# A change to a kernel

A Trainium2 kernel in raw Bass. Each change is traced through the code before it is run; then its result is given, and at the end why.

## The inputs

From the reference program:

~~~python
D_MODEL = 1024
BATCH = 1
SEQ = 1024
DEPTH = 1
DEC_BATCH = 8
DEC_SEQ = 4
PAST_LEN = 1024
PAGE_SIZE = 128
MLA_HEADS = 8
MLA_NOPE = 64
MLA_ROPE = 32
MLA_V = 64
MLA_Q_LORA = 256
MLA_KV_LORA = 128
MLA_SCALE = (MLA_NOPE + MLA_ROPE) ** -0.5
Q_BLOCK = 128
RET_HEADS = 4
RET_DK = 128
RET_DV = 128
RET_CHUNK = 128
N_EXPERTS = 64
N_GROUPS = 8
TOPK_GROUPS = 4
TOP_K = 6
EXPERT_FF = 256
SHARED_FF = 256
ROUTED_SCALE = 2.5
MOE_BLOCK = 128
ROPE_BASE = 10000.0
LN_EPS = 1e-5
RMS_EPS = 1e-6
DEEPNORM_ALPHA = (2 * DEPTH) ** 0.25
DEEPNORM_BETA = (8 * DEPTH) ** -0.25
IN_SPLITS = (MLA_Q_LORA, MLA_KV_LORA, MLA_ROPE, RET_HEADS * RET_DK, RET_HEADS * RET_DK,
             RET_HEADS * RET_DV, RET_HEADS * RET_DV, D_MODEL, D_MODEL)
IN_WIDTH = sum(IN_SPLITS)
kernel_name = 'hybrid_mla_retention_moe_deepnorm_step'
~~~

The reference program's inputs, by name, type and shape:

~~~text
x_prompt: float32 [1, 1024, 1024]
x_sample: float32 [8, 4, 1024]
cache_ckv: float32 [80, 128, 128]
cache_krope: float32 [80, 128, 32]
state_ret: float32 [8, 4, 128, 128]
page_table: int32 [8, 8]
w_in: float32 [1024, 4512]
q_norm_g: float32 [256]
w_q_up: float32 [256, 768]
kv_norm_g: float32 [128]
w_uk: float32 [128, 512]
w_uv: float32 [128, 512]
ret_gn_g: float32 [512]
w_mla_o: float32 [512, 1024]
w_ret_o: float32 [512, 1024]
w_out: float32 [1024, 1024]
ln1_g: float32 [1024]
ln1_b: float32 [1024]
w_router: float32 [1024, 64]
router_bias: float32 [64]
w_exp_gate: float32 [64, 1024, 256]
w_exp_up: float32 [64, 1024, 256]
w_exp_down: float32 [64, 256, 1024]
w_sh_gate: float32 [1024, 256]
w_sh_up: float32 [1024, 256]
w_sh_down: float32 [256, 1024]
ln2_g: float32 [1024]
ln2_b: float32 [1024]
~~~

## The kernel

This version passes the check below. Parts that the changes do not touch are left out, as marked.

~~~python
from contextlib import ExitStack
import concourse.bass as bass
from concourse import mybir
ALU = mybir.AluOpType
ACT = mybir.ActivationFunctionType
F32 = mybir.dt.float32
F32R = mybir.dt.float32r
I32 = mybir.dt.int32
U32 = mybir.dt.uint32
AX = mybir.AxisListType
P = 128
D = 1024
KD = D // P
NT = 9
TOK = NT * P
IN_W = 4512
GATE_W = 2560
CW = 244
NCHUNK = (IN_W - GATE_W) // CW
XT = 1056
TC = XT // 3
QL, KVL, ROPE, NOPE, VD, HEADS = 256, 128, 32, 64, 64, 8
# ... lines 23 to 33 left out
RMS_EPS, LN_EPS = 1e-6, 1e-5
# ... lines 35 to 42 left out
def project(nc, passed, x_hi, x_lo, gw_sb, gw_in, gates, rot, rot_in, a_rot, ident, id_in, a_ident, xT, w_in, w_gate, proj):
    with ExitStack() as ctx:
        sb = lambda n, s, d=F32: ctx.enter_context(nc.sbuf_tensor(n, s, d))
        sem = lambda n: ctx.enter_context(nc.semaphore(n))
# ... lines 47 to 79 left out
        pv = proj.rearrange("(t p) n -> p t n", p=P)
        @block.sync
        def _(sp):
# ... lines 83 to 94 left out
            with sp.Fori(0, NCHUNK // 2 - 1) as r:
                for c in range(2):
                    split, by_dve, by_act = sp.snap(r * 4 + (2 * c + 2)), sp.snap(r * 8 + (4 + 4 * c)), sp.snap(r * 8 + (4 + 4 * c))
# ... lines 98 to 178 left out
        def _(dve):
# ... lines 180 to 197 left out
            def body(r, last=False):
                def between(j):
# ... lines 200 to 205 left out
                    elif j in (6, 10) and last:
                        n = (j - 6) // 4
                        dve.wait_ge(gw_rounded, n + 1)
                        v.tensor_tensor(gw_lo[:, n], gw_sb[:, n], gw_hi[:, n].bitcast(F32), ALU.subtract).then_inc(gw_split, 1)
# ... lines 210 to 214 left out
        def _(act):
            s_ = nc.scalar
            def round_weights(c, n_in):
                act.wait_ge(w_in_sem[c], n_in)
                act.sem_inc(passed, 1)
                for h in range(2):
                    s_.copy(w_hi[:, c, h * H:(h + 1) * H], w_sb[:, c, h * H:(h + 1) * H]).then_inc(w_rounded, 1)
            def rounded(t):
# ... lines 223 to 225 left out
                s_.copy(x_hi[:, :, rows(t)], x_sb[:, :, rows(t)]).then_inc(x_rounded, 1)
# ... lines 227 to 237 left out
            def body(r, last=False):
                def between(j):
# ... lines 240 to 245 left out
                    elif j in (5, 7) and last:
                        n = (j - 5) // 2
                        act.wait_ge(gw_in[n], 16)
                        s_.copy(gw_hi[:, n], gw_sb[:, n]).then_inc(gw_rounded, 1)
                evac(act, s_.copy, 1, free_by_act, act_out, r, between)
            with act.Fori(0, NCHUNK // 2 - 1) as r:
# ... lines 252 to 264 stand in the diff
        qT = sb("qT", [P, HEADS, XT])
        kT = sb("kT", [P, HEADS, S])
        sums = sb("sums", [P, HEADS, 8])
        rinv = sb("rinv", [P, HEADS, 8])
# ... lines 269 to 278 left out
        st_s = sb("st_s", [P, 2, 8])
        s_new = sb("s_new", [P, NS])
        olat_n = sb("olat_n", [P, KVL])
        olat = sb("olat", [P, HEADS, DB, DQ])
# ... lines 283 to 291 stand in the diff
        page_kvT, page_kv = page_both[:, :, :, 0:P], page_both[:, :, :, P:2 * P]
        page_krT = pages[:, 8192:9216]
        cqT = pages[:, 0:2 * XT].rearrange("p (k t) -> p k t", k=2)
        cos4 = pages[:, 2112:2112 + XT]
        sin4 = pages[:, 3168:3168 + XT]
        w_q = pages[:, 4224:6272].rearrange("p (k b n) -> p k b n", k=2, b=8)
        w_uk = pages[:, 6272:6784]
        wukT = pages[0:NOPE, 6784:7808].rearrange("p (h n) -> p h n", h=HEADS)
        v_all = mixT[:, 0:4, :].rearrange("p k t -> p (k t)")[:, 0:8 * HEADS * VD].rearrange("p (t n) -> p t n", t=8)
# ... lines 301 to 311 stand in the diff
        block = ctx.enter_context(nc.Block())
        pv = proj.rearrange("(t p) n -> p t n", p=P)
        PARTS = ((0, 512), (512, 512), (S, NS))
        CONSTS = 3
# ... lines 316 to 326 left out
        after = lambda m: first[m] + n_groups(m)
# ... lines 328 to 350 left out
            if is_s(m) and g == 2:
                return pT[0:NS, b, 0:P]
            return pT[:, b, 0:n * P].rearrange("p (b n) -> p b n", n=P)
        @block.sync
# ... lines 355 to 363 stand in the diff
            sp.dma_start(wukT, a["w_ukT_h"].rearrange("h p n -> p h n")).then_inc(w_in_s, 16)
            sp.dma_start(mask[:], a["causal"]).then_inc(const_in, 16)
            sp.dma_start(smask[:], a["causal_s"]).then_inc(const_in, 16)
            sp.dma_start(ptab[:], a["page_table"].rearrange("(o b) j -> o (b j)", o=1)).then_inc(ptab_in, 16)
            sp.wait_ge(ptab_in, 16)
# ... lines 369 to 376 left out
            def load_pages(g):
                for s in range(GS):
                    for j in range(8):
                        n = (g * GS + s) * 8 + j
                        one = page_of(g, s, j)
                        if n == 0:
                            sp.wait_ge(r_mul, 12)
                            sp.sem_inc(passed, 1)
                            sp.wait_ge(n_ok, 24)
                            sp.sem_inc(passed, 1)
                            sp.wait_ge(ql_mm, 1)
                            sp.sem_inc(passed, 1)
                        if g and s == 0 and j == 0:
                            sp.wait_ge(s_done, at_s[0] + 1)
                            sp.sem_inc(passed, 1)
                            sp.wait_ge(sv_done, 1)
                            sp.sem_inc(passed, 1)
# ... lines 394 to 398 left out
            r_raw, w_raw, sg, r_in, w_in, sg_in = nxt
            sp.wait_ge(s_done, at_s[1] + 1)
            sp.wait_ge(sv_done, 2)
            for j in range(2):
                sp.dma_start(w_raw[:, j], a["w_mix"][j]).then_inc(w_in[j], 16)
            for k in range(4):
                sp.dma_start(r_raw[:, k], retT[k * P:(k + 1) * P, :]).then_inc(r_in, 16)
            for s in range(2):
                sp.dma_start(sg[:, s], gateT[D * s:D * s + P, :]).then_inc(sg_in, 16)
# ... lines 408 to 419 stand in the diff
            pool.wait_ge(bd_clear, 1)
            pool.wait_ge(qrs_ok, 1)
            for b in range(DB):
# ... lines 423 to 427 left out
            for n, m in enumerate(ends):
# ... lines 429 to 432 left out
                g.tensor_copy(rb[:], rinv[:, 2 * p:2 * p + 2, 4 * c:4 * c + 4].rearrange("p r j -> p j r").unsqueeze(3).broadcast_to([P, 4, 2, VD])).then_inc(rb_ok, 1)
        @block.vector
        def _(dve):
            v = nc.vector
            for u in range(8):
# ... lines 438 to 448 stand in the diff
            def turned_parts(x):
                c, r = x // 2, x % 2
                at = slice(c * TC, (c + 1) * TC)
                dve.wait_ge(r_ok, 4 * max(x - 1, 0))
                if x == 0:
                    dve.wait_ge(w_in_s, 64)
# ... lines 455 to 476 left out
            def softmax_max(m):
                dve.wait_ge(s_done, m + 1)
                if is_s(m):
# ... lines 480 to 482 left out
                    v.tensor_reduce(col(0), slot(m, S), AX.X, ALU.max, negate=True).then_inc(smax, 1)
                    dve.wait_ge(smax, 4 * g + 2)
                    v.tensor_reduce(col(1), s_new[:], AX.X, ALU.max, negate=True).then_inc(smax, 1)
# ... lines 486 to 494 left out
                v.tensor_tensor(own, own, mask[:].unsqueeze(1).broadcast_to([P, h, P]), ALU.add).then_inc(masked, 1)
                dve.wait_ge(masked, tiles_to(m) + 1)
                dve.wait_ge(exp_done, max(m - 1, 0))
                v.tensor_reduce(nmax[:, m % 2, 0:h], s[:, :, 0:(i + 1) * P], AX.X, ALU.max, negate=True).then_inc(max_done, 1)
# ... lines 499 to 507 left out
            def normalise(m):
# ... lines 509 to 511 left out
                v.tensor_tensor(oT[:, p, 512 * c:512 * (c + 1)], pO[:, c, :], rec[:], ALU.mult).then_inc(o_ok, 1)
# ... lines 513 to 522 left out
            dve.wait_ge(const_in, 16 * CONSTS)
# ... lines 524 to 545 left out
            for r in range(2):
                v.tensor_copy(oT[VD * r:VD * (r + 1), :, S:XT], pO[0:64, 0, 0:HEADS * NS].rearrange("p (k r n) -> p k r n", r=2, n=NS)[:, :, r, :]).then_inc(os_ok, 1)
        @block.scalar
        def _(act):
            s_ = nc.scalar
            for g, (lo, w) in enumerate(PARTS):
                act.wait_ge(kv_T, g + 1)
                s_.copy(ckvT[:, lo:lo + w], bank(g)[:, 0:w]).then_inc(ckvT_ok, 1)
            for g, (lo, w) in enumerate(PARTS):
# ... lines 555 to 564 stand in the diff
                s_.copy(kT[0:64, 2 * p, c * 512:(c + 1) * 512], bank((6 + u) % 8)[0:64]).then_inc(k_act, 1)
            for t in range(0, 8, 2):
                act.wait_ge(v_mm, t + 1)
                s_.copy(v_all[:, t, :], bank((14 + t) % 8)).then_inc(v_act, 1)
            act.wait_ge(const_in, 16 * CONSTS)
# ... lines 570 to 581 left out
            def expo(m):
# ... lines 583 to 585 left out
                if is_s(m):
                    g = ITEMS[m][1]
                    s_.activation(prob[:, m % 2, 0:S], slot(m, S), ACT.Exp, bias=st_s[:, g, 2:3], accum_out=st_s[:, g, 3:4])
                    s_.activation(prob[:, m % 2, S:], s_new[:], ACT.Exp, bias=st_s[:, g, 2:3], accum_out=st_s[:, g, 4:5]).then_inc(exp_done, 1)
                    return
                heads, i = ITEMS[m]
                for r, h in enumerate(heads):
                    at = slice(512 * r, 512 * r + (i + 1) * P)
                    ins = s_.activation(prob[:, m % 2, at], slot(m, S)[:, at], ACT.Exp, bias=nmax[:, m % 2, r:r + 1], accum_out=sums[:, h, i:i + 1])
# ... lines 595 to 620 left out
        def _(pe):
            t_ = nc.tensor
            def turn(u, src, rows, part, done):
                lo = 4 * part
                for t in range(lo, min(lo + 4, NT)):
                    n = P if t < 8 else NS
                    mm = t_.transpose(bank(u % 8)[0:rows, (t - lo) * P:(t - lo) * P + n], src(t)[0:n], ident[0:n, 0:n])
                mm.then_inc(done, 1)
            for g in range(3):
                turn(g, lambda t: ckv[:, t, :], P, g, kv_T)
            for g in range(3):
                turn(3 + g, lambda t: krp[:, t, :], 96, g, kr_T)
            pe.wait_ge(w_kv_in, 32)
            pe.wait_ge(ckvT_ok, 3)
            for u in range(8):
                p, c = u // 2, u % 2
                if u >= 5:
                    pe.wait_ge(krT_ok, u - 4 if u < 8 else 3)
                t_.matmul(bank((6 + u) % 8), w_uk[:, p * P:(p + 1) * P], ckvT[:, c * 512:(c + 1) * 512], start=True, stop=True).then_inc(k_mm, 1)
            for t in range(8):
# ... lines 641 to 647 stand in the diff
                turn(22 + u, lambda t: cq[:, t, (u // 3) * P:(u // 3 + 1) * P], P, u % 3, cq_T)
            pe.wait_ge(v_act, 4)
            pe.wait_ge(v_dve, 4)
            pe.wait_ge(cqT_ok, 6)
            pe.wait_ge(w_in_s, 64)
# ... lines 653 to 669 left out
            pe.wait_ge(kr_spread, 1)
# ... lines 671 to 728 left out
            def spread(m):
# ... lines 730 to 732 left out
                for j in range(4):
                    mm = t_.transpose(pT[:, gi % 2, j * P:(j + 1) * P], rb[:, j].rearrange("p r d -> p (r d)"), ident[:])
                mm.then_inc(pt_done, 1)
            def sample_values(g):
                evacuated(at_s[g])
                pe.wait_ge(smax, 4 * g + 1)
                for j in range(9):
                    for b in range(GS):
# ... lines 741 to 743 left out
                        else:
                            mm = t_.matmul(out, pTs_new[:, 32 * b:32 * b + 32], ckv[0:NS, 8, :], start=False, stop=True)
                mm.then_inc(sv_done, 1)
            def sample_turn(g):
                pe.wait_ge(on_ok, g + 1)
                t_.transpose(pO[:, 1, 384:512], olat_n[:], ident[:]).then_inc(ot_done, 1)
# ... lines 750 to 767 left out
                mm = t_.matmul(pO[0:64, 0, h * NS:(h + 1) * NS], wuv[:, h * VD:(h + 1) * VD], olat[:, h].rearrange("p b q -> p (b q)"), start=True, stop=True)
            mm.then_inc(os_done, 1)
def retention(nc, passed, x_hi, x_lo, gw_sb, gw_in, first, rot, rot_in, ident, id_in, ckv, krp, a, proj, retT, gateT, out_ret_p, out_ret_s, out_ckv_p, out_ckv_s, out_kr_p, out_kr_s):
    with ExitStack() as ctx:
        sb = lambda n, s, d=F32: ctx.enter_context(nc.sbuf_tensor("r_" + n, s, d))
        sem = lambda n: nc.alloc_semaphore("r_" + n)
        HR = 4
        lat_kr = sb("lat_kr", [P, NT, ROPE])
# ... lines 776 to 783 stand in the diff
        qdec = sb("qdec", [P, TOK])
# ... lines 785 to 792 stand in the diff
        kds = sb("kds", [NS, DB, P])
        qT = sb("qT", [P, TOK])
        kT = sb("kT", [P, TOK])
        qd = sb("qd", [P, TOK])
# ... lines 797 to 804 left out
        mhalf = sb("mhalf", [P, NT])
# ... lines 806 to 808 left out
        gng = sb("gng", [P, HR])
        gw_hi, gw_lo, gate_ps, gw_rounded, gw_split, g_mm = first
        g_out = sb("g_out", [P, 2, XT])
        srg = sb("srg", [P, 2, XT])
        rT = sb("rT", [P, XT])
        ps = [ctx.enter_context(nc.psum_tensor(f"r_ps{i}", [P, 512], F32)) for i in range(6)] + gate_ps
# ... lines 815 to 824 stand in the diff
        CH = 5
        UNITS = 3 * CH
        NCH = HR * CH
        @block.sync
        def _(sp):
# ... lines 830 to 835 left out
            def gate_weights(n):
                sp.wait_ge(gw_rounded, n - 1)
                sp.wait_ge(gw_split, n - 1)
                sp.dma_start(gw_sb[:, n % 2], a["w_gate"][n]).then_inc(gw_in[n % 2], 16)
            def raw(i, h):
                x, ready = ((raw_q, rq_in), (raw_k, rk_in), (raw_v, rv_in))[i]
                at = R0 + 512 * i + P * h
                sp.dma_start(x[:], pv[:, :, at:at + P]).then_inc(ready, 16)
# ... lines 844 to 852 left out
            def turned_out(h):
                sp.wait_ge(r_ev, 3 * h + 3)
                sp.dma_start(retT[h * P:(h + 1) * P, :], rT[:]).then_inc(r_out, 16)
            for h in range(HR):
                for i in range(2, CH):
# ... lines 858 to 860 left out
                        turned_out(h - 1)
                    if h == 0 and i == 3:
                        sp.dma_start(gng[:], a["ret_gn_gT"]).then_inc(gng_in, 16)
                        sp.dma_start(ckv, pv[:, :, QL:QL + KVL]).then_inc(lat_in, 16)
# ... lines 865 to 870 stand in the diff
                        sp.wait_ge(k_rot, 6 * h + 6)
                        raw(1, h + 1)
                if h + 1 < HR:
                    gate_weights(CH * (h + 1))
                stores(h)
                if h == 2:
                    sp.wait_ge(ckv_ok, 1)
                    sp.dma_start(out_ckv_p.rearrange("(t p) c -> p t c", p=P), ckv[:, 0:8, :]).then_inc(lat_out, 16)
                    sp.dma_start(out_ckv_s, ckv[0:NS, 8, :]).then_inc(lat_out, 16)
                    sp.wait_ge(kr_ok, 2)
                    sp.dma_start(out_kr_p.rearrange("(t p) c -> p t c", p=P), krp[:, 0:8, NOPE:]).then_inc(lat_out, 16)
                    sp.dma_start(out_kr_s, krp[0:NS, 8, NOPE:]).then_inc(lat_out, 16)
                if h + 1 < HR:
# ... lines 884 to 889 left out
            turned_out(HR - 1)
            sp.wait_ge(state_out, 32 * HR)
            sp.wait_ge(r_out, 16 * HR)
            sp.wait_ge(lat_out, 64)
        @block.gpsimd
        def _(pool):
            g = nc.gpsimd
            g.memset(mhalf[:], -0.5).then_inc(pl, 1)
            g.memset(on[:, 8, :], 0.0).then_inc(pl, 1)
            g.memset(mv[:], 1.0).then_inc(pl, 1)
            g.memset(krp, 0.0).then_inc(pl, 1)
            g.memset(qd_s[:], 0.0).then_inc(pl, 1)
            pool.wait_ge(rot_in, 16)
            pool.wait_ge(pl, 5)
            cos, sin = rot[:, 0], rot[:, 1]
            for h in range(HR):
                x1, x2 = raw_k[:, :, 0:64], raw_k[:, :, 64:P]
                pool.wait_ge(rk_in, 16 * h + 16)
                g.tensor_tensor(tk[:, 0], x1, cos, ALU.mult).then_inc(k_rot, 1)
                g.tensor_tensor(tk[:, 1], x2, sin, ALU.mult).then_inc(k_rot, 1)
                pool.wait_ge(k_rot, h * 6 + 2)
                pool.wait_ge(turned, 6 * h)
                g.tensor_tensor(kr[:, :, 0:64], tk[:, 0], tk[:, 1], ALU.subtract).then_inc(k_rot, 1)
                pool.wait_ge(k_rot, h * 6 + 3)
                g.tensor_tensor(tk[:, 0], x2, cos, ALU.mult).then_inc(k_rot, 1)
                g.tensor_tensor(tk[:, 1], x1, sin, ALU.mult).then_inc(k_rot, 1)
                pool.wait_ge(k_rot, h * 6 + 5)
                g.tensor_tensor(kr[:, :, 64:P], tk[:, 0], tk[:, 1], ALU.add).then_inc(k_rot, 1)
                pool.wait_ge(k_rot, h * 6 + 6)
# ... lines 919 to 922 left out
                g.tensor_tensor(kds[:], kr[0:NS, 8:9, :].broadcast_to([NS, DB, P]), cols[0:NS, 1:1 + DB].unsqueeze(2).broadcast_to([NS, DB, P]), ALU.mult).then_inc(k_dec, 1)
                pool.wait_ge(var_ok, h + 1)
                g.tensor_tensor(rstd[:], vare[:], mhalf[:], ALU.pow).then_inc(rstd_ok, 1)
# ... lines 926 to 931 stand in the diff
            cos, sin = rot[:, 0], rot[:, 1]
            def split(n):
                if n < NCH:
                    dve.wait_ge(gw_rounded, n + 1)
                    v.tensor_tensor(gw_lo[:, n % 2], gw_sb[:, n % 2], gw_hi[:, n % 2].bitcast(F32), ALU.subtract).then_inc(gw_split, 1)
            def rotate(h):
                if h == 0:
                    dve.wait_ge(rot_in, 16)
                    dve.wait_ge(pl, 3)
                dve.wait_ge(rq_in, 16 * h + 16)
                x1, x2 = raw_q[:, :, 0:64], raw_q[:, :, 64:P]
                v.tensor_tensor(tq[:, 0], x1, cos, ALU.mult).then_inc(q_rot, 1)
                v.tensor_tensor(tq[:, 1], x2, sin, ALU.mult).then_inc(q_rot, 1)
                dve.wait_ge(q_rot, h * 6 + 2)
                dve.wait_ge(turned, 6 * h)
                v.tensor_tensor(qr[:, :, 0:64], tq[:, 0], tq[:, 1], ALU.subtract).then_inc(q_rot, 1)
                dve.wait_ge(q_rot, h * 6 + 3)
                v.tensor_tensor(tq[:, 0], x2, cos, ALU.mult).then_inc(q_rot, 1)
                v.tensor_tensor(tq[:, 1], x1, sin, ALU.mult).then_inc(q_rot, 1)
                dve.wait_ge(q_rot, h * 6 + 5)
                v.tensor_tensor(qr[:, :, 64:P], tq[:, 0], tq[:, 1], ALU.add).then_inc(q_rot, 1)
# ... lines 953 to 958 left out
            def gained(h):
                dve.wait_ge(gng_in, 16)
                dve.wait_ge(srg_ok, 3 * h + 3)
                dve.wait_ge(r_out, 16 * h)
                for g in range(3):
                    n = 512 if g < 2 else NS
                    dve.wait_ge(r_turned, 3 * h + g + 1)
                    at = slice(512 * g, 512 * g + n)
                    v.scalar_tensor_tensor(rT[:, at], ps[2 + g][:, 0:n], gng[:, h:h + 1], srg[:, h % 2, at], ALU.mult, ALU.mult).then_inc(r_ev, 1)
            def latents_key():
                sq = tq[:].rearrange("p a t c -> p (a t c)").rearrange("p (t c) -> p t c", t=NT)
                t16 = tq[:].rearrange("p a t c -> p (a t c)")[:, 0:4 * NT * HALF].rearrange("p (a t c) -> p a t c", a=4, t=NT)
                dve.wait_ge(lat_in, 64)
                dve.wait_ge(q_rot, 12)
                v.tensor_tensor(sq, ckv, ckv, ALU.mult).then_inc(lat_dv, 1)
                dve.wait_ge(lat_dv, 1)
                v.tensor_reduce(lat_s[:, 0, :], sq, AX.X, ALU.add).then_inc(lat_dv, 1)
                dve.wait_ge(lat_dv, 2)
                v.tensor_scalar(lat_s[:, 0, :], lat_s[:, 0, :], 1.0 / KVL, RMS_EPS, ALU.mult, ALU.add).then_inc(lat_var, 1)
                x1, x2 = lat_kr[:, :, 0:HALF], lat_kr[:, :, HALF:ROPE]
                v.tensor_tensor(t16[:, 0], x1, lat_rot[:, 0], ALU.mult).then_inc(lat_dv, 1)
                v.tensor_tensor(t16[:, 1], x2, lat_rot[:, 1], ALU.mult).then_inc(lat_dv, 1)
                v.tensor_tensor(t16[:, 2], x2, lat_rot[:, 0], ALU.mult).then_inc(lat_dv, 1)
                v.tensor_tensor(t16[:, 3], x1, lat_rot[:, 1], ALU.mult).then_inc(lat_dv, 1)
                dve.wait_ge(lat_dv, 6)
                dve.wait_ge(pl, 5)
                v.tensor_tensor(krp[:, :, NOPE:NOPE + HALF], t16[:, 0], t16[:, 1], ALU.subtract).then_inc(kr_ok, 1)
                v.tensor_tensor(krp[:, :, NOPE + HALF:], t16[:, 2], t16[:, 3], ALU.add).then_inc(kr_ok, 1)
            def latents_norm():
                dve.wait_ge(lat_rstd, 1)
                v.tensor_tensor(ckv, ckv, lat_s[:, 1, :].unsqueeze(2).broadcast_to([P, NT, KVL]), ALU.mult).then_inc(lat_dv, 1)
                dve.wait_ge(lat_dv, 7)
                v.tensor_tensor(ckv, ckv, lat_g[:].unsqueeze(1).broadcast_to([P, NT, KVL]), ALU.mult).then_inc(ckv_ok, 1)
                dve.wait_ge(kr_ok, 2)
            for h in range(HR):
# ... lines 994 to 1007 left out
                if h == 0:
                    dve.wait_ge(pl, 5)
                dve.wait_ge(os_mm, h)
                v.tensor_tensor(qd_own, qT[:, S:S + NS].rearrange("p (b q) -> p b q", b=DB), qdec[:, S:S + NS].rearrange("p (b q) -> p b q", b=DB), ALU.mult).then_inc(qs_ok, 1)
                for g in range(2):
                    dve.wait_ge(att_mm, h * 3 + g + 1)
                    v.tensor_tensor(attT[:, 4 * g:4 * g + 4, :], ps[2 + g][:].rearrange("p (c n) -> p c n", n=P), dmask[:].unsqueeze(1).broadcast_to([P, 4, P]), ALU.mult).then_inc(att_ok, 1)
# ... lines 1015 to 1017 left out
                for n in range(8):
# ... lines 1019 to 1026 left out
                    if n == 3:
# ... lines 1028 to 1031 left out
                        split(CH * h + 3)
                split(CH * h + 4)
                for n in range(NT):
# ... lines 1035 to 1038 left out
                    if n < 8:
                        if n % 4 == 0:
                            dve.wait_ge(o_mm, h * 2 + n // 4 + 1)
                        v.bn_stats(bst[:, n, :], ps[2 + n // 4][:, (n % 4) * P:(n % 4 + 1) * P]).then_inc(dv, 1)
                    else:
                        dve.wait_ge(os_mm, h + 1)
                        v.bn_stats(bst[0:NS, n, :], ps[4][0:NS, P:2 * P]).then_inc(dv, 1)
                for n in range(NT):
                    rows = P if n < 8 else NS
                    dve.wait_ge(dv, h * 18 + n + 1)
                    v.bn_aggr(mv[0:rows, n, :], bst[0:rows, n, :]).then_inc(dv, 1)
                dve.wait_ge(dv, h * 18 + 18)
                v.tensor_scalar(vare[:], mv[:, :, 1], LN_EPS, None, ALU.add).then_inc(var_ok, 1)
# ... lines 1052 to 1058 stand in the diff
            def rounded(n):
                if n < NCH:
                    act.wait_ge(gw_in[n % 2], 16 * (n // 2) + 16)
                    act.wait_ge(g_mm, 3 * max(n - 1, 0))
                    s_.copy(gw_hi[:, n % 2], gw_sb[:, n % 2]).then_inc(gw_rounded, 1)
            def unit(h, u):
# ... lines 1065 to 1068 left out
                if i == 0:
                    if c == 0 and h >= 2:
                        act.wait_ge(r_ev, 3 * (h - 1))
# ... lines 1072 to 1077 left out
                if c == 2:
                    act.wait_ge(g_ev, 3 * m + 3)
                    act.dma_start(gateT[m * P:(m + 1) * P, :], g_out[:, m % 2]).then_inc(g_stored[m % 2], 16)
            for h in range(HR):
# ... lines 1082 to 1105 left out
                act.wait_ge(r_turned, 3 * h)
# ... lines 1107 to 1115 left out
            for c in range(2):
                act.wait_ge(g_stored[c], 16 * (HR * (CH - 1) // 2))
        @block.tensor
        def _(pe):
# ... lines 1120 to 1126 left out
            def gates(h, lo, hi):
# ... lines 1128 to 1146 left out
            for h in range(HR):
# ... lines 1148 to 1180 left out
                pe.wait_ge(r_ev, 3 * h)
# ... lines 1182 to 1194 left out
                gates(h, 6, 8)
# ... lines 1196 to 1214 left out
                gates(h, 8, 9)
                pe.wait_ge(kv_ok, h * 8 + 4)
                keys_values(1)
                gates(h, 9, 11)
                outputs(1)
                if h < HR - 1:
                    gates(h, 11, UNITS)
# ... lines 1222 to 1227 stand in the diff
        sem = lambda n: nc.alloc_semaphore("x_" + n)
        wo_hi, wo_lo = wo
        wo_raw = oT.rearrange("p k t -> p (k t)")[:, 0:KD * 512].rearrange("p (k n) -> p k n", k=KD)
        oT_hi = sb("oT_hi", [P, 4, XT], F32R)
# ... lines 1232 to 1234 left out
        r_raw, w_raw, sg0, r_in, w_in_s, sg0_in = nxt
# ... lines 1236 to 1238 left out
        t1 = pages[:, 5632 + 2 * XT:5632 + 2 * XT + 2 * TC].rearrange("p (u n) -> p u n", u=2)
        t2 = pages[:, 4224:4224 + 2 * TC].rearrange("p (u n) -> p u n", u=2)
        A = [ctx.enter_context(nc.psum_tensor(f"x_A{i}", [P, 512], F32)) for i in range(3)]
        B = [ctx.enter_context(nc.psum_tensor(f"x_B{i}", [P, 512], F32)) for i in range(3)]
        filled, o_hi_ok, o_lo_ok, r_hi_ok, r_lo_ok, w_hi_ok, w_lo_ok, a_done, b_done, ta_ok, tb_ok, mixed, \
            wo_in, wo_hi_ok, wo_lo_ok = [sem(n) for n in (
                "filled o_hi_ok o_lo_ok r_hi_ok r_lo_ok w_hi_ok w_lo_ok a_done b_done ta_ok tb_ok mixed "
                "wo_in wo_hi_ok wo_lo_ok").split()]
        sg_in = (sg0_in, sem("sg_in1"))
        block = ctx.enter_context(nc.Block())
        @block.sync
        def _(sp):
            def gates(j):
                for s in range(2):
                    sp.dma_start(sg[j % 2][:, s], gateT[D * s + j * P:D * s + (j + 1) * P, :]).then_inc(sg_in[j % 2], 16)
            gates(1)
            def weights(j):
                sp.wait_ge(w_hi_ok, 2 * j - 3)
                sp.wait_ge(w_lo_ok, 2 * j - 3)
                sp.dma_start(w_raw[:, j % 2], a["w_mix"][j]).then_inc(w_in_s[j % 2], 16)
# ... lines 1259 to 1265 left out
            sp.dma_start(pages[:, 0:KD * 512].rearrange("p (k n) -> p k n", k=KD), a["w_out"].rearrange("(k p) n -> p k n", p=P)[:, :, 512:D]).then_inc(wo1_in, 16)
# ... lines 1267 to 1280 left out
        def _(act):
            s_ = nc.scalar
            def weights(j, q):
                act.wait_ge(w_in_s[j % 2], 16 * (j // 2) + 16)
# ... lines 1285 to 1400 left out
def trunk(nc, passed, begun, mixT, ident, early, wo_parts, m_parts, wb, gu_in, ready, pages, wo1_in, w_d, d_in, a, h_rows, base, tok_list, meta):
    with ExitStack() as ctx:
        sb = lambda n, s, d=F32: ctx.enter_context(nc.sbuf_tensor("m_" + n, s, d))
        sem = lambda n: nc.alloc_semaphore("m_" + n)
# ... lines 1405 to 1417 left out
        mhalf = sb("mhalf", [P, 1])
# ... lines 1419 to 1908 left out
def experts(nc, passed, begun, acc_in, pages, ident, wb, gu_in, ready, w_d, d_in, early, ln2_in, a, h_rows, tok_list, meta, base):
    with ExitStack() as ctx:
        sb = lambda n, s, d=F32: ctx.enter_context(nc.sbuf_tensor("e_" + n, s, d))
        sem = lambda n: ctx.enter_context(nc.semaphore("e_" + n))
# ... lines 1913 to 2164 left out
def finish(nc, pages, acc_in, early, ln2_in, out_p, out_s):
    with ExitStack() as ctx:
        sb = lambda n, s, d=F32: ctx.enter_context(nc.sbuf_tensor("c_" + n, s, d))
        sem = lambda n: ctx.enter_context(nc.semaphore("c_" + n))
# ... lines 2169 to 2175 left out
        mhalf = sb("mhalf", [P, 1])
        pl, sum_ok, shift_ok, sq_ok, var_ok, rstd_ok, gained, out_ok, o_out = [sem(n) for n in "pl sum_ok shift_ok sq_ok var_ok rstd_ok gained out_ok o_out".split()]
# ... lines 2178 to 2195 left out
        def _(act):
            s_ = nc.scalar
            def total(t):
                act.wait_ge(acc_in[t], 16)
                act.wait_ge(sum_ok, max(t - 1, 0))
                s_.activation(junk[:, t % 2], acc[:, t, :], ACT.Copy, accum_out=sums[:, t, 0:1]).then_inc(sum_ok, 1)
            def squares(t):
                act.wait_ge(shift_ok, t + 1)
                act.wait_ge(sq_ok, t)
                s_.activation(junk[:, 2], acc[:, t, :], ACT.Square, bias=shift[:, t:t + 1], accum_out=sums[:, t, 1:2]).then_inc(sq_ok, 1)
# ... lines 2206 to 2211 left out
        def _(dve):
# ... lines 2213 to 2216 left out
            def variance(t):
                dve.wait_ge(sq_ok, t + 1)
# ... lines 2219 to 2234 left out
def program(nc, a, o):
    def dram(name, shape, dt=F32):
        return nc.dram_tensor("d_" + name, shape, dt).ap()
    proj = dram("proj", (TOK, IN_W - GATE_W))
    retT = dram("retT", (512, XT))
    gateT = dram("gateT", (2 * D, XT))
# ... lines 2241 to 2244 left out
    with nc.semaphore("passed") as passed, ExitStack() as whole:
        gw_in, gu_in, x_in, hb_out, d_in, w_mix_in = [[whole.enter_context(nc.semaphore(f"{n}{s}")) for s in range(c)] for n, c in
                                      (("gw_in", 2), ("gu_in", 4), ("x_in_e", 4), ("hb_out", 3), ("d_in", 4), ("w_mix_in", 2))]
        acc_in = [whole.enter_context(nc.semaphore(f"acc_in{t}")) for t in range(NT)]
        id_in, lists_ok, g_ok, z_out, gw_rounded, gw_split, g_mm, rot_in, r_in, sg0_in, wo1_in, ln2_in, x_turned, xT_act, xT_dve, gu_done = [whole.enter_context(nc.semaphore(n)) for n in "id_in lists_ok g_ok z_out gw_rounded gw_split g_mm rot_in r_in sg0_in wo1_in ln2_in x_turned xT_act xT_dve e_gu_done".split()]
        ident = whole.enter_context(nc.sbuf_tensor("ident", [P, P], F32))
        early = whole.enter_context(nc.sbuf_tensor("early", [P, 2 * D], F32))
        ckv = early[:, 0:NT * KVL].rearrange("p (t c) -> p t c", t=NT)
        krp = early[:, NT * KVL:NT * (KVL + NOPE + ROPE)].rearrange("p (t c) -> p t c", t=NT)
        with (nc.sbuf_tensor("x_hi", [P, KD, XT], F32R) as x_hi, nc.sbuf_tensor("x_lo", [P, KD, XT], F32R) as x_lo,
              nc.sbuf_tensor("gw_sb", [P, 2, KD, P], F32) as gw_sb, nc.sbuf_tensor("gw_hi", [P, 2, KD, P], F32R) as gw_hi,
              nc.sbuf_tensor("gw_lo", [P, 2, KD, P], F32R) as gw_lo, nc.sbuf_tensor("rot", [P, 2, NT, 64], F32) as rot, nc.psum_tensor("gate_ps0", [P, 512], F32) as gate_ps0,
              nc.psum_tensor("gate_ps1", [P, 512], F32) as gate_ps1):
# ... lines 2258 to 2264 stand in the diff
            pages = ctx.enter_context(nc.sbuf_tensor("pages", [P, 9216], F32))
            w_d = mixT[:].rearrange("p k t -> p (k t)")[:, 0:8 * D].rearrange("p (s k n) -> p s k n", s=4, k=2)
# ... lines 2267 to 2273 stand in the diff
                    at = nc.sbuf_base
                    wo.append(ctx.enter_context(nc.sbuf_tensor(f"wo{c}_{part}", [P, KD, 512], F32R)))
                    wb.append(nc.alloc_sbuf_tensor_at(f"wb{len(wb)}", [P, 2, KD, FF], F32, offset=at))
            halves(0)
            with nc.cleanup_on_exit():
                mixing(nc, passed, mixT, oT, pages, nxt, wo, wo1_in, a, gateT, h_rows, base, tok_list)
            halves(1)
            for part in ("hi", "lo"):
                at = nc.sbuf_base
                m_parts.append(ctx.enter_context(nc.sbuf_tensor(f"m_{part}", [P, 2, KD, P], F32R)))
                for q in range(2):
                    xg.append(nc.alloc_sbuf_tensor_at(f"xg{len(xg)}", [P, D], F32, offset=at + 4 * D * q))
# ... lines 2286 to 2292 left out
            begun = (GX, pages[:, 0:2 * D].rearrange("p (c k n) -> p c k n", c=2, k=KD), x_turned, xT_act, xT_dve, gu_done)
            with nc.cleanup_on_exit():
                trunk(nc, passed, begun, mixT, ident, early, wo, m_parts, wb, gu_in, ready, pages, wo1_in, w_d, d_in, a, h_rows, base, tok_list, meta)
            experts(nc, passed, begun, acc_in, pages, ident, wb, gu_in, ready, w_d, d_in, early, ln2_in, a, h_rows, tok_list, meta, base)
            finish(nc, pages, acc_in, early, ln2_in, o["y_p"], o["y_s"])
def host_arrays(i):
# ... lines 2299 to 2309 left out
    wq = i["w_q_up"].reshape(QL, HEADS, NOPE + ROPE)
# ... lines 2311 to 2380 left out
~~~

## The check

Each version is built for the chip and then run in the instruction-level simulator with its race detector on. The run must end, and the outputs must be finite and agree with the reference within bounds. A version can fail by a data race, a semaphore race, a deadlock, NaN or inf, wrong values, a read of memory that it has not written, or a refusal by the build. The simulator fills memory that was never written with NaN and refuses most reads of bytes that still belong to an earlier tile.

## Change 1, to the kernel above

~~~diff
--- before.py
+++ after.py
@@ -252,13 +252,11 @@
                 body(r)
             body(NCHUNK // 2 - 1, last=True)
             s_.activation(warm[:], warm[:], ACT.Sigmoid).then_inc(warmed, 1)
-def attention(nc, passed, mixT, oT, pages, early, ident, ckv, krp, nxt, a, proj, retT, gateT):
+def attention(nc, passed, cq_at, mixT, oT, pages, early, ident, ckv, krp, nxt, a, proj, retT, gateT):
     with ExitStack() as ctx:
         sb = lambda n, s, d=F32: ctx.enter_context(nc.sbuf_tensor("t_" + n, s, d))
         sem = lambda n: nc.alloc_semaphore("t_" + n)
         GS = DB // 2
-        stat = sb("stat", [P, 2, NT])
-        mhalf = sb("mhalf", [P, NT])
         qg = sb("qg", [P, 2])
         ckvT = sb("ckvT", [P, XT])
         wuv = sb("wuv", [P, HEADS * VD])
@@ -283,9 +281,8 @@
         ptab = sb("ptab", [1, DB * 8], I32)
         turned = sb("turned", [P, 16, 512])
         turned_flat = turned[:].rearrange("p a b -> p (a b)")
-        cq = turned_flat[:, 0:NT * QL].rearrange("p (t c) -> p t c", t=NT)
+        cq = nc.alloc_sbuf_tensor_at("t_cq", [P, NT, QL], F32, offset=cq_at)
         rt = turned_flat[:, NT * (QL + KVL):NT * (QL + KVL) + 4 * TC].rearrange("p (a s c) -> p a s c", a=2, s=2)
-        sq_q = turned_flat[:, 5120:5120 + QL]
         pTs = early[:, 0:8 * P].rearrange("p (j n) -> p j n", n=P)
         pTs_new = early[0:NS, 9 * P:10 * P]
         page_both = pages[:, 0:8192].rearrange("p (s j c) -> p s j c", s=GS, j=8)
@@ -301,11 +298,11 @@
         pS = ctx.enter_context(nc.psum_tensor("t_S", [P, 4, 512], F32))
         pT = ctx.enter_context(nc.psum_tensor("t_T", [P, 2, 512], F32))
         pO = ctx.enter_context(nc.psum_tensor("t_O", [P, 2, 512], F32))
-        (const_in, cq_in, ptab_in, w_kv_in, w_in_s, dv, pl, sq_ok, cq_ok, kv_T, kr_T, ckvT_ok, krT_ok, kr_spread,
+        (const_in, ptab_in, w_kv_in, w_in_s, kv_T, kr_T, ckvT_ok, krT_ok, kr_spread,
          k_mm, k_act, k_dve, v_mm, v_act, v_dve, cq_T, cqT_ok, n_mm, n_ok, r_mm, r_mul, r_ok, ql_mm, ql_ok, qrs_ok, bd_ok, bd_clear, rinv_ok, rb_ok,
          s_done, masked, max_done, exp_done, pt_done, pt_act, pt_dve, o_done, o_ok, smax, ssum, sv_done, on_ok, ot_done, ot_ok,
          os_done, os_ok, kvT_in) = [sem(n) for n in (
-            "const_in cq_in ptab_in w_kv_in w_in dv pl sq_ok cq_ok kv_T kr_T ckvT_ok krT_ok kr_spread "
+            "const_in ptab_in w_kv_in w_in kv_T kr_T ckvT_ok krT_ok kr_spread "
             "k_mm k_act k_dve v_mm v_act v_dve cq_T cqT_ok n_mm n_ok r_mm r_mul r_ok ql_mm ql_ok qrs_ok bd_ok bd_clear rinv_ok rb_ok "
             "s_done masked max_done exp_done pt_done pt_act pt_dve o_done o_ok smax ssum sv_done on_ok ot_done ot_ok "
             "os_done os_ok kvT_in").split()]
@@ -355,9 +352,7 @@
         def _(sp):
             sp.dma_start(w_uk, a["w_uk"]).then_inc(w_kv_in, 16)
             sp.dma_start(wuv[:], a["w_uv"]).then_inc(w_kv_in, 16)
-            sp.dma_start(cq, pv[:, :, 0:QL]).then_inc(cq_in, 16)
             sp.dma_start(qg[:], a["q_norm_gT"]).then_inc(const_in, 16)
-            sp.wait_ge(cq_in, 16)
             sp.dma_start(w_q.rearrange("p k b n -> p (k b n)"), a["w_q_ext"]).then_inc(w_in_s, 16)
             sp.dma_start(cos4, a["rope_q"][0]).then_inc(w_in_s, 16)
             sp.dma_start(sin4, a["rope_q"][1]).then_inc(w_in_s, 16)
@@ -408,12 +403,7 @@
         @block.gpsimd
         def _(pool):
             g = nc.gpsimd
-            g.memset(mhalf[:], -0.5).then_inc(pl, 1)
             g.memset(bd[:], 0.0).then_inc(bd_clear, 1)
-            pool.wait_ge(pl, 1)
-            pool.wait_ge(dv, 1)
-            g.tensor_tensor(stat[:, 1, :], stat[:, 0, :], mhalf[:], ALU.pow).then_inc(pl, 1)
-            pool.wait_ge(pl, 2)
             pool.wait_ge(krT_ok, 2)
             g.tensor_copy(kT[64:96, 1:HEADS, :], kT[64:96, 0:1, :].broadcast_to([32, HEADS - 1, S])).then_inc(kr_spread, 1)
             pool.wait_ge(kr_spread, 1)
@@ -438,11 +428,6 @@
                 p, c = u // 2, u % 2
                 dve.wait_ge(k_mm, u + 1)
                 v.tensor_copy(kT[0:64, 2 * p + 1, c * 512:(c + 1) * 512], bank((6 + u) % 8)[64:P]).then_inc(k_dve, 1)
-                if u == 4:
-                    dve.wait_ge(sq_ok, NT)
-                    v.tensor_scalar(stat[:, 0, :], stat[:, 0, :], 1.0 / QL, RMS_EPS, ALU.mult, ALU.add).then_inc(dv, 1)
-            dve.wait_ge(pl, 2)
-            v.tensor_tensor(cq, cq, stat[:, 1, :].unsqueeze(2).broadcast_to([P, NT, QL]), ALU.mult).then_inc(cq_ok, 1)
             for t in range(1, 8, 2):
                 dve.wait_ge(v_mm, t + 1)
                 v.tensor_copy(v_all[:, t, :], bank((14 + t) % 8)).then_inc(v_dve, 1)
@@ -555,10 +540,6 @@
                 act.wait_ge(kr_T, g + 1)
                 dst = kT[64:96, 0, lo:lo + w] if g < 2 else krs[:]
                 s_.copy(dst, bank(3 + g)[64:96, 0:w]).then_inc(krT_ok, 1)
-            act.wait_ge(cq_in, 16)
-            for t in range(NT):
-                act.wait_ge(sq_ok, t)
-                s_.activation(sq_q, cq[:, t, :], ACT.Square, accum_out=stat[:, 0, t:t + 1]).then_inc(sq_ok, 1)
             for u in range(8):
                 p, c = u // 2, u % 2
                 act.wait_ge(k_mm, u + 1)
@@ -641,7 +622,6 @@
                 pe.wait_ge(k_act, t + 1)
                 pe.wait_ge(k_dve, t + 1)
                 t_.matmul(bank((14 + t) % 8), ckvT[:, t * P:(t + 1) * P], wuv[:], start=True, stop=True).then_inc(v_mm, 1)
-            pe.wait_ge(cq_ok, 1)
             for u in range(6):
                 pe.wait_ge(v_act, (u + 2) // 2)
                 pe.wait_ge(v_dve, (u + 1) // 2)
@@ -776,8 +756,10 @@
         lat_rot = sb("lat_rot", [P, 2, NT, HALF])
         lat_g = sb("lat_g", [P, KVL])
         lat_s = sb("lat_s", [P, 2, NT])
-        raw_q = sb("raw_q", [P, NT, P])
-        raw_k = sb("raw_k", [P, NT, P])
+        cq_at = nc.sbuf_base
+        raw_qk = sb("raw_qk", [P, 2, NT, P])
+        raw_q, raw_k = raw_qk[:, 0], raw_qk[:, 1]
+        cq = raw_qk[:].rearrange("p a t c -> p (a t c)").rearrange("p (t c) -> p t c", t=NT)
         raw_v = sb("raw_v", [P, NT, P])
         dmask = sb("dmask", [P, P])
         dmask_s = sb("dmask_s", [NS, NS])
@@ -785,8 +767,10 @@
         cols = sb("cols", [P, 11])
         st_in = sb("st_in", [P, DB, P])
         st_out = sb("st_out", [P, DB, P])
-        tq = sb("tq", [P, 2, NT, 64])
-        tk = sb("tk", [P, 2, NT, 64])
+        tqk = sb("tqk", [P, 2, 2, NT, 64])
+        tq, tk = tqk[:, 0], tqk[:, 1]
+        cq_squares = tqk[:].rearrange("p a b t c -> p (a b t c)").rearrange("p (t c) -> p t c", t=NT)
+        cq_s = sb("cq_s", [P, 2, NT])
         qr = sb("qr", [P, NT, P])
         kr = sb("kr", [P, NT, P])
         kd = sb("kd", [P, 8, P])
@@ -815,10 +799,10 @@
         g_stored = [sem(f"g_stored{c}") for c in range(2)]
         rq_in, rk_in, rv_in, head_in, pl, dv, q_rot, k_rot, k_dec, turned, ev, qd_ok, att_mm, att_ok, kv_mm, kv_ok, o_mm, \
             os_mm, qs_ok, var_ok, rstd_ok, nb_ok, norm_ok, state_out, sto_ok, g_ev, sig_ok, srg_ok, \
-            r_turned, r_ev, r_out, gng_in, lat_in, lat_dv, lat_var, lat_rstd, ckv_ok, kr_ok, lat_out = [sem(n) for n in (
+            r_turned, r_ev, r_out, gng_in, lat_in, lat_dv, lat_var, lat_rstd, ckv_ok, kr_ok, lat_out, cq_in, cq_dv, cq_var, cq_rstd = [sem(n) for n in (
                 "rq_in rk_in rv_in head_in pl dv q_rot k_rot k_dec turned ev qd_ok att_mm att_ok kv_mm kv_ok o_mm "
                 "os_mm qs_ok var_ok rstd_ok nb_ok norm_ok state_out sto_ok g_ev sig_ok srg_ok "
-                "r_turned r_ev r_out gng_in lat_in lat_dv lat_var lat_rstd ckv_ok kr_ok lat_out").split()]
+                "r_turned r_ev r_out gng_in lat_in lat_dv lat_var lat_rstd ckv_ok kr_ok lat_out cq_in cq_dv cq_var cq_rstd").split()]
         block = ctx.enter_context(nc.Block())
         pv = proj.rearrange("(t p) n -> p t n", p=P)
         R0 = QL + KVL + ROPE
@@ -865,6 +849,10 @@
                         sp.dma_start(lat_kr[:], pv[:, :, QL + KVL:R0]).then_inc(lat_in, 16)
                         sp.dma_start(lat_rot[:].rearrange("p s t c -> p (s t c)"), a["rope16"]).then_inc(lat_in, 16)
                         sp.dma_start(lat_g[:], a["kv_norm_g"].partition_broadcast(P)).then_inc(lat_in, 16)
+                    if i == 3 and h == HR - 1:
+                        sp.wait_ge(q_rot, 6 * HR)
+                        sp.wait_ge(k_rot, 6 * HR)
+                        sp.dma_start(cq, pv[:, :, 0:QL]).then_inc(cq_in, 16)
                     if i == 2 and h + 1 < HR:
                         sp.wait_ge(q_rot, 6 * h + 6)
                         raw(0, h + 1)
@@ -926,6 +914,8 @@
                 if h == 1:
                     pool.wait_ge(lat_var, 1)
                     g.tensor_tensor(lat_s[:, 1, :], lat_s[:, 0, :], mhalf[:], ALU.pow).then_inc(lat_rstd, 1)
+            pool.wait_ge(cq_var, 1)
+            g.tensor_tensor(cq_s[:, 1, :], cq_s[:, 0, :], mhalf[:], ALU.pow).then_inc(cq_rstd, 1)
         @block.vector
         def _(dve):
             v = nc.vector
@@ -1052,7 +1042,18 @@
                 dve.wait_ge(rstd_ok, h + 1)
                 v.scalar_tensor_tensor(nbias[:], mv[:, :, 0], -1.0, rstd[:], ALU.mult, ALU.mult).then_inc(nb_ok, 1)
                 split(CH * h + 5)
+            dve.wait_ge(cq_in, 16)
+            dve.wait_ge(q_rot, 6 * HR)
+            dve.wait_ge(k_rot, 6 * HR)
+            v.tensor_tensor(cq_squares, cq, cq, ALU.mult).then_inc(cq_dv, 1)
+            dve.wait_ge(cq_dv, 1)
+            v.tensor_reduce(cq_s[:, 0, :], cq_squares, AX.X, ALU.add).then_inc(cq_dv, 1)
+            dve.wait_ge(cq_dv, 2)
+            v.tensor_scalar(cq_s[:, 0, :], cq_s[:, 0, :], 1.0 / QL, RMS_EPS, ALU.mult, ALU.add).then_inc(cq_var, 1)
             gained(HR - 1)
+            dve.wait_ge(cq_rstd, 1)
+            v.tensor_tensor(cq, cq, cq_s[:, 1, :].unsqueeze(2).broadcast_to([P, NT, QL]), ALU.mult).then_inc(cq_dv, 1)
+            dve.wait_ge(cq_dv, 3)
         @block.scalar
         def _(act):
             s_ = nc.scalar
@@ -1222,6 +1223,7 @@
             gates(HR - 1, 11, 13)
             turn_out(HR - 1)
             gates(HR - 1, 13, UNITS)
+    return cq_at
 def mixing(nc, passed, mixT, oT, pages, nxt, wo, wo1_in, a, gateT, h_rows, base, tok_list):
     with ExitStack() as ctx:
         sb = lambda n, s, d=F32: ctx.enter_context(nc.sbuf_tensor("x_" + n, s, d))
@@ -2258,7 +2260,7 @@
             gates = (gw_hi, gw_lo, [gate_ps0, gate_ps1], gw_rounded, gw_split, g_mm)
             project(nc, passed, x_hi, x_lo, gw_sb, gw_in, gates, rot, rot_in, a["rope64"], ident, id_in, a["ident"], a["xT"], a["w_in"], a["w_gate"], proj)
             with nc.cleanup_on_exit():
-                retention(nc, passed, x_hi, x_lo, gw_sb, gw_in, gates, rot, rot_in, ident, id_in, ckv, krp, a, proj, retT, gateT, o["ret_p"], o["ret_s"],
+                cq_at = retention(nc, passed, x_hi, x_lo, gw_sb, gw_in, gates, rot, rot_in, ident, id_in, ckv, krp, a, proj, retT, gateT, o["ret_p"], o["ret_s"],
                           o["ckv_p"], o["ckv_s"], o["kr_p"], o["kr_s"])
         with nc.sbuf_tensor("mixT", [P, KD, XT], F32) as mixT, ExitStack() as ctx:
             oT = mixT[:, 4:8, :]
@@ -2267,7 +2269,7 @@
             nxt = (pages[:, 0:4 * XT].rearrange("p (k t) -> p k t", k=4), early[:].rearrange("p (j k n) -> p j k n", j=2, k=8),
                    pages[:, 5632:5632 + 2 * XT].rearrange("p (s t) -> p s t", s=2), r_in, w_mix_in, sg0_in)
             with nc.cleanup_on_exit():
-                attention(nc, passed, mixT, oT, pages, early, ident, ckv, krp, nxt, a, proj, retT, gateT)
+                attention(nc, passed, cq_at, mixT, oT, pages, early, ident, ckv, krp, nxt, a, proj, retT, gateT)
             wo, wb, m_parts, xg = [], [], [], []
             def halves(c):
                 for part in ("hi", "lo"):
~~~

### Trace

1. The hunks in order.
   - `attention` gains `cq_at` and drops `stat` and `mhalf`.
   - `cq` becomes `nc.alloc_sbuf_tensor_at("t_cq", [P, NT, QL], F32, offset=cq_at)`, and `sq_q` goes.
   - Semaphores `cq_in`, `dv`, `pl`, `sq_ok`, `cq_ok` leave attention.
   - SP loses the cq load and its wait.
   - Pool loses the memset of `mhalf` and the pow.
   - DVE loses the variance and the scaling, ACT the squares, PE `pe.wait_ge(cq_ok, 1)`.
   - In `retention`, `raw_q` and `raw_k` become halves of `raw_qk`, `tq` and `tk` halves of `tqk`. New are `cq`, `cq_squares`, `cq_s` and semaphores `cq_in`, `cq_dv`, `cq_var`, `cq_rstd`.
   - SP loads cq at head 3, Pool does the pow, DVE squares, reduces and scales.
   - `retention` returns `cq_at`, and `program` hands it on.

2. Shapes in retention. `raw_qk` holds 2·9·128 = 2304 floats per partition, and cq needs 9·256 = 2304. `tqk` holds 2·2·9·64 = 2304, the size of `cq_squares`. `tq` stays [P, 2, 9, 64] and contiguous, so the `sq` and `t16` views of `latents_key` still form. Growth is the 72 bytes of `cq_s`. These close.

3. Could the cq load overwrite `raw_q` or `raw_k` while they are needed? SP waits `q_rot` 24 and `k_rot` 24, with HR = 4. Each head posts six increments on each. The last raw reads are the fifth increments, and the sixth follows a wait for them. All raw reads printed are finished by 24. No `raw(0, 4)` or `raw(1, 4)` is issued, because those calls need `h + 1 < HR`. This closes.

4. Can those SP waits hang? At head 0 the same loop waits `q_rot` 6 before `raw(0, 1)`, then `k_rot` 6. At head 2 it waits 18 and loads head 3. Head 3's rotations need `rq_in` 64, `rk_in` 64 and `turned` 18, the last coming from head 2's turns. None is posted by the new load. The exact place of `rotate(h)` is left out; no printed line forms a cycle.

5. The DVE chain.
   - `dve.wait_ge(cq_in, 16)` guards the only DMA on that semaphore.
   - Squares post `cq_dv` 1, waited for before the reduction, which posts 2, waited for before the in-place scale and add. That posts `cq_var` 1.
   - Pool waits it, reads `cq_s[:, 0]` and `mhalf`, writes `cq_s[:, 1]`, posts `cq_rstd` 1.
   - DVE waits that, scales cq in place, and waits `cq_dv` 3.

   The Trainium skill's Vector engine page says that the pipeline drain does not make a same-engine read after write safe. Each such pair here has its semaphore. `tq` and `tk` are idle after 24 and 24. The operands are SBUF fp32, start at partition 0, and no PSUM reaches Pool.

6. Does `gained(HR - 1)`, placed between, block Pool? Pool's pow comes after its head loop, whose last wait is `var_ok` 4, posted by DVE before the cq work. `gained(3)` waits `r_turned`, `srg_ok` and `r_out` 48; `turned_out(2)` for the last is issued in SP's head 3 loop. The new DVE wait for `cq_in` depends only on the SP load. No circle appears among the printed lines.

7. Where does `cq_at` fall? With B the common base after `ident` and `early`: `x_hi` and `x_lo` take 33792 each, the three gate buffers 8192 each, `rot` 4608, total 96768. Then `lat_kr` 1152, `lat_rot` 1152 (HALF = 16, half of ROPE), `lat_g` 512, `lat_s` 72, giving cq_at = B + 99656, end B + 108872. Padding could shift this by a few tens of bytes.

8. What of attention lies there? `mixT` 33792 and `pages` 36864 end at B + 70656. `qg` 8, `ckvT` 4224 and `wuv` 2048 bring `qT` to B + 76936, ending at B + 110728. The cq bytes lie wholly inside `qT`: 22720 to 31936 from its start, or heads 5 to 7. `kT` begins after them.

9. Is `qT` written before cq is consumed? PE turns all six cq parts, `turn(22 + u, lambda t: cq[:, t, :]...)`, then waits `cqT_ok` 6 before the query products. Copies into `cqT` follow `cq_T`, raised by the last transpose of each part. The Trainium skill's TensorE page says that matmuls complete in program order, so that increment covers its part. Query writes to `qT` come from products after that wait. Earlier printed DVE, ACT and Pool work writes `kT`, `ckvT`, `krs`, `v_all` and `bd`. The exact `qT` writers are left out; the printed chain orders cq before any query product, so the overlap is safe as a matter of time.

10. Does PE lose order by dropping `cq_ok`? Turn 22 uses bank 6, with `v_act` 1 covering value tile 0. Turn 23 uses bank 7, with `v_dve` 1 covering tile 1. Turn 27 uses bank 3 (27 mod 8), with `v_act` 3 and `v_dve` 3 covering tile 5 (bank 19 mod 8 = 3). Bank reuse closes. SP's old wait ordered the load into `turned` before SP's later loads, those into `pages` among them, and none of these writes `turned`.

11. Who writes `t_cq` before that first read, under that name? Nobody in attention: its DMA and its DVE scaling are both removed. The values were put there through `raw_qk`, the retention tensor `r_raw_qk`, whose context has ended. DVE's final `cq_dv` wait proves that the physical bytes are finished, but ownership is another matter. `t_cq` is a fresh allocation by address, and its first access is PE's transpose read.

12. Do other names in the code carry data this way? `ckv` and `krp` are views of the living tensor `early`, and `nxt` uses `pages` and `early`. `wb` and `xg` are allocated by address, but the loads that fill `wb` carry their own semaphores (`gu_in`); the printed lines show no value written as `wo` and read as `wb`. So cq is the only printed case in which a value crosses under two allocations. The stated check refuses most reads of bytes that still belong to an earlier tile, and the bytes belong to `r_raw_qk`.

13. Weighing. Arithmetic, semaphore counts, engine legality and time order all close. Left-out uses of the deleted attention names `dv`, `pl` or `mhalf` cannot be checked. The remaining fault is met on every schedule: the first PE transpose of `cq` reads `t_cq`, never written as such, over bytes still owned by retention's `raw_qk`. The forecast is a refused read there. The doubt is whether the simulator tracks owners for a tensor placed by explicit address; if it tracks only whether the bytes were written, the version passes, since step 9 keeps the values whole.

Verdict before the run: it reads memory that it has not written, or goes out of bounds (chance of passing: 39 in 100).

### Result

The version was refused by the build.

~~~text
AssertionError: SBUF tensor t_cq_3950 offset=124872 not aligned to 32
  line 2379, in kernel: program(nc, a, o)
  line 2272, in program: attention(nc, passed, cq_at, mixT, oT, pages, early, ident, ckv, krp, nxt, a, proj, retT, gateT)
  line 284, in attention: cq = nc.alloc_sbuf_tensor_at("t_cq", [P, NT, QL], F32, offset=cq_at)
~~~

## Trying a fix

The message rejects the address given to `t_cq`: 124872 = 32·3902 + 8. It is what `cq_at = nc.sbuf_base` recorded in `retention`, directly after `lat_s`, whose 2·9 floats take 72 bytes, two blocks of 32 plus 8. The tensors printed before it have sizes divisible by 32, so `lat_s` leaves the base 8 past a boundary; without its 72 bytes the value is 124800 = 32·3900. The added `cq_at` line sets the fault off. A repair must record an aligned address that is exactly where `raw_qk` starts. Rounding only in `attention` would rest on how the allocator pads `raw_qk`. Allocating `raw_qk` before `lat_s` needs no such assumption. The similar captures before `wo` and `m_parts` follow tensors whose sizes are multiples of 32, and raised no message.

~~~diff
--- before.py
+++ after.py
@@ -756,7 +756,7 @@
         lat_rot = sb("lat_rot", [P, 2, NT, HALF])
         lat_g = sb("lat_g", [P, KVL])
-        lat_s = sb("lat_s", [P, 2, NT])
         cq_at = nc.sbuf_base
         raw_qk = sb("raw_qk", [P, 2, NT, P])
+        lat_s = sb("lat_s", [P, 2, NT])
         raw_q, raw_k = raw_qk[:, 0], raw_qk[:, 1]
         cq = raw_qk[:].rearrange("p a t c -> p (a t c)").rearrange("p (t c) -> p t c", t=NT)
~~~

The captured base becomes 124800, aligned to 32, and both names cover the same 9216 bytes. Only the order of two tensors changes, so the total should stay the same. In `attention` the range still lies inside `qT`, which is written only after the turns. The risks are what the build stop hid: a refusal of values carried under two names, or a left-out use of a deleted name. The closed time order makes passing likely. Chance of passing: 83 in 100.

The patched version failed with a data race.

~~~text
RaceCondition: Serialization hazard (Pool instruction with Q7 core 4 writing SBUF partitions 64-79 then Pool instruction with Q7 core 0 writing SBUF partitions 64-79): the earlier instruction is Pool instruction #52 and engine Pool is only synchronized with Pool instructions through #51 when the current instruction issues; two Q7 cores both reading, or both writing, the same 16 SBUF partitions at the same time can corrupt data and hang the Pool engine (seen on trn2 hardware). Make the Pool engine wait for the earlier instruction's completion before it issues the current one.
Earlier instruction:
I-5491 :  PL Memset out=[dt.float32@t_bd_set:[[256, 128], [1, 256]]] mode=Const constant=0  update:S[t_bd_clear]++1
Current instruction:
[cut]
~~~

### A second try, on top of the first

The run shows that the first try cured the alignment: the build now passes, and a second fault that it hid appears. The earlier instruction is `g.memset(bd[:], 0.0)`, on all 128 partitions, where core 4 writes partitions 64-79. The current one is cut; it writes the same partitions with core 0, which fits the next Pool instruction, the `g.tensor_copy` into `kT[64:96, 1:HEADS, :]`, since cores count from the operand's start partition. Change 1 deleted `pool.wait_ge(pl, 2)`. That count came from the pow behind the memset, so the wait had also kept the memset apart from the copy. The waits left before the copy cover only `krT_ok`; `pool.wait_ge(bd_clear, 1)` stands after it. The repair must have Pool wait for `bd_clear` 1 before the copy.

~~~diff
--- before.py
+++ after.py
@@ -405,4 +405,5 @@
             g = nc.gpsimd
             g.memset(bd[:], 0.0).then_inc(bd_clear, 1)
+            pool.wait_ge(bd_clear, 1)
             pool.wait_ge(krT_ok, 2)
             g.tensor_copy(kT[64:96, 1:HEADS, :], kT[64:96, 0:1, :].broadcast_to([32, HEADS - 1, S])).then_inc(kr_spread, 1)
~~~

The memset itself posts `bd_clear` 1 and waits for nothing later, so the added wait cannot hang, and it puts the memset's completion before the copy. The later wait for the same count stays harmless. The new cq pow in `retention` starts at partition 0 like its neighbours. What remains open is whether another deleted wait ordered something in a left-out line, or the read of `t_cq` is refused. Chance of passing: 84 in 100.

The patched version passed the check.

The run confirms both repairs together for the check; the patched version was not run on a chip. The aligned base was already tested in the first try, which got past the build. The added wait is the order that `pool.wait_ge(pl, 2)` used to give, so it cures the fault and orders nothing more than before. No part of the change is given up. The first forecast's "which is written only after the turns" rests partly on left-out lines that write `qT`.

## Why change 1 failed

The rule comes from the build, as the message puts it: a tensor placed by explicit address as `t_cq` is here must start on a multiple of 32 bytes. Before the change `cq` was a view of `turned`, so no recorded address was needed.

The second rule comes from the race detector: two Pool instructions in which different Q7 cores both write, or both read, the same 16 partitions need a completion wait or an explicit drain between them, since program order does not hold the cores apart. The deleted wait on `pl` had supplied it.

On a chip. The build refuses this version, so no program exists and nothing reaches a chip.

The trace in hindsight. Step 7 is where the build fault was missed. It computed "cq_at = B + 99656" and added "Padding could shift this by a few tens of bytes" without asking whether the number was a legal start. The odd 72 bytes of `lat_s` stood in its own sum. It also took `nc.sbuf_base` to be the address that `raw_qk` would receive, which is in doubt when the base is unaligned. Step 8 does the same after `qg`, whose 8 bytes leave the base off a boundary. If that start is rounded up, `qT` moves by 24 bytes, and the cq bytes still lie inside it.

Step 10 asked what PE and SP lose with the deleted waits, but not Pool. Step 1 names the memset of `mhalf` and the pow and leaves out the two waits on `pl` that went with them, so the `bd` memset and the copy into `kT` were never compared core by core. Step 13's claim that the time order closes is false for the same reason: nothing made Pool wait for that memset before the copy.

Steps 11 to 13 forecast a refused read of `t_cq` over `raw_qk`. The patched version keeps exactly that hand-over under two names, with PE as first reader in `attention`, and it passes; the check has no such ownership fault here. Step 13's other branch, that "the version passes" if only written bytes are tracked, fails too: the address is refused first, and the Pool hazard stands behind it.

To carry over. Where a change saves `nc.sbuf_base` for a later `alloc_sbuf_tensor_at`, take the size of the tensor allocated directly before it modulo 32, since a small tensor there, such as a 72-byte one, leaves the saved offset unaligned. Where it deletes a wait along with the work it served, ask which other instructions, of that engine or of another, the wait also kept apart.
